# A change to a kernel

A Trainium2 kernel in raw Bass. Each change is traced through the code before it is run; then its result is given, and at the end why.

## The inputs

From the reference program:

~~~python
D_MODEL = 1024
BATCH = 1
SEQ = 256
DEPTH = 2
HEAD_DIM = 64
N_MIXERS = 2
DSW_GROUPS = ((128, 1), (512, 4), (2048, 16))
DSW_N_GROUPS = len(DSW_GROUPS)
DSW_HEADS_PER_GROUP = D_MODEL // (2 * HEAD_DIM)
DSW_HEADS = DSW_N_GROUPS * DSW_HEADS_PER_GROUP
DSW_OUT_WIDTH = DSW_HEADS_PER_GROUP * HEAD_DIM
MOBA_HEADS = D_MODEL // HEAD_DIM
MOBA_BLOCK = 256
MOBA_TOPK = 3
MOBA_Q_CHUNK = 32
D_FF = 4 * D_MODEL
REL_BUCKETS = 32
REL_MAX_DISTANCE = 2048
BIAS_HEADS = max(DSW_HEADS, MOBA_HEADS)
N_A_LAYERS = (DEPTH + 1) // 2
N_B_LAYERS = DEPTH // 2
EPS = 1e-6
NEG = -1e30
SCALE = HEAD_DIM ** -0.5
CTX_LEN = 256
GRID_W = 64
ROPE_THETA = 10000.0
QBLK = 128
A_HEADS = (D_MODEL // 2) // HEAD_DIM
A_KV_HEADS = A_HEADS // 4
A_WIDTH = A_HEADS * HEAD_DIM
B_WIDTH = D_MODEL - A_WIDTH
CONV_WIDTH = 31
AB_IN = A_WIDTH + 2 * A_KV_HEADS * HEAD_DIM + 2 * B_WIDTH
C_HEADS = (D_MODEL // 2) // HEAD_DIM
C_KV_HEADS = C_HEADS // 4
C_WIDTH = C_HEADS * HEAD_DIM
WINDOW = 128
def setup_inputs(seed=0):
    out = dict(first_inputs(seed))
    for name, value in second_inputs(seed + 1).items():
        if name != "x":
            out[name + "_2"] = value
    return out
def setup_inputs(seed=0):
    import zlib
    import numpy as np
    out = dict(_drawn_inputs(seed))
    spreads = {}
    factors = {'norm_mix': 4.647,
     'norm_ffn': 3.232,
     'a_q_gain': 8.0,
     'a_k_gain': 8.0,
     'b_q_gain': 8.0,
     'b_k_gain': 8.0,
     'ctx_2': 3.723,
     'mod_b_2': 2.802,
     'ln1_g_2': 8.0,
     'ln2_g_2': 5.759,
     'q_norm_a_2': 8.0,
     'k_norm_a_2': 8.0,
     'conv_b_2': 8.0,
     'conv_ln_g_2': 8.0,
     'conv_ln_b_2': 8.0,
     'q_norm_c_2': 8.0,
     'k_norm_c_2': 22.826,
     'sink_c_2': 8.0,
     'pool_scale_2': 8.0,
     'rt_grp_b_2': 8.0,
     'rt_exp_b_2': 8.0}
    for name, (base, spread) in spreads.items():
        noise = np.random.default_rng([zlib.crc32(name.encode()), seed]).standard_normal(out[name].shape)
        drawn = base * np.exp(spread * noise) if base else spread * noise
        out[name] = jnp.asarray(drawn.astype(out[name].dtype))
    for name, factor in factors.items():
        out[name] = (out[name] * factor).astype(out[name].dtype)
    return out
~~~

## The kernel

This version passes the check below. Parts that the changes do not touch are left out, as marked.

~~~python
from contextlib import ExitStack
import numpy as np
import concourse.bass as bass
from concourse import mybir
def Record(**fields):
    return type("Record", (), fields)
F32, I32, U32 = mybir.dt.float32, mybir.dt.int32, mybir.dt.uint32
ALU, ACT, AX = mybir.AluOpType, mybir.ActivationFunctionType, mybir.AxisListType.X
P = 128
D = 1024
KD = D // P
SEQ = CTX = 256
HD = 64
SCALE = HD ** -0.5
# ... lines 15 to 52 left out
def shape_constants():
# ... lines 54 to 61 left out
    parts["first"] = np.tile(EG - np.arange(EG), (P, 1))
# ... lines 63 to 69 left out
    col = 0
# ... lines 71 to 122 left out
    def tiles(self, n, trips=1):
# ... lines 124 to 141 left out
def build(nc, ins, out):
    ctx = ExitStack()
    with ctx:
# ... lines 145 to 163 left out
        hx = sb("hx", [P, 2, D])
        xn = sb("xn", [P, 2, D])
# ... lines 166 to 171 left out
        modacc = sb("modacc", [P, 4, BANK])
# ... lines 173 to 178 left out
        PS = ctx.enter_context(nc.psum_tensor("PS", [P, 8, BANK], F32))
# ... lines 180 to 182 left out
        ident = C("ident")
        def area(off, *shape):
            n = int(np.prod(shape))
            assert off + n <= ARENA, (off, n)
            a = arena[:, off:off + n]
            if len(shape) == 2:
                return a.rearrange("p (a b) -> p a b", a=shape[0])
            if len(shape) == 3:
                return a.rearrange("p (a b c) -> p a b c", a=shape[0], b=shape[1])
            return a
        XT = area(0, KD, SEQ + CTX)
# ... lines 194 to 203 left out
        rows_d = dram("rows_d", (SEQ + CTX, 4, D))
        mod_d = dram("mod_d", (2, 2, 6 * D))
        R = Ring()
# ... lines 207 to 230 left out
        T_cd, T_cdo = R.tiles(3), R.tiles(2)
# ... lines 232 to 240 left out
        s_const, s_x, s_half = sem("const_loaded"), sem("x_loaded"), sem("first_weight_half_loaded")
        s_set = sem("silu_zeroed_ones_set")
# ... lines 243 to 251 stand in the diff
                           turned=(s.turned, b.turned + 4),
                           done=[(s.out_act, b.out_act + 4), (s.out_dve, b.out_dve + 4)],
                           read=[(s.norm, b.norm + 2), (s.squares, b.squares + 2)])
        def raw_norm_stage(src, gain, added, order, banks, col, inverse_col):
            rooted = int(order is BY_TOKENS)
            s, b = shared("norm", squares=2, root=rooted, norm=rooted, turned=4, out_act=2, out_dve=2)
            return Record(src=src, gain=gain, added=added, order=order, banks=banks, s=s, b=b,
                          total=small[:, col:col + 2], eps2=small[:, col + 2:col + 4], root=small[:, col + 4:col + 6],
                          inverse=small[:, inverse_col:inverse_col + 2],
# ... lines 261 to 265 left out
        def at(eng, *events):
            for s, v in events:
                eng.wait_ge(s, v)
        def pe_norm(pe, n):
            for t in range(2):
                pe.wait_ge(n.s.norm, n.b.norm + t + 1)
                for k in range(KD):
                    col = (k % 2) * SEQ + t * P
                    mm = pe.transpose(PS[:, n.bank + k // 2, col:col + P], xn[:, t, k * P:(k + 1) * P], ident)
                    if t == 1 and k % 2:
                        mm.then_inc(n.s.turned, 1)
        def pe_raw_turn(pe, n, i):
# ... lines 278 to 282 left out
            mm.then_inc(n.s.turned, 1)
        def act_raw_out(act, n, i):
            t, h = n.order[i]
            act.wait_ge(n.s.turned, n.b.turned + i + 1)
# ... lines 287 to 290 left out
        def dve_raw_out(dve, n, i):
            t, h = n.order[i]
            dve.wait_ge(n.s.turned, n.b.turned + i + 1)
# ... lines 294 to 297 left out
        def act_raw_square(act, n, t):
            for h in range(2):
                at(act, *n.added(t, h))
            act.activation(xn[:, t], n.src[:, t], ACT.Square, accum_out=n.total[:, t:t + 1]).then_inc(n.s.squares, 1)
        def act_raw_root(act, n):
            act.wait_ge(n.s.squares, n.b.squares + 2)
            root(act, n.root, n.total, D).then_inc(n.s.root, 1)
        def dve_raw_scales(dve, n):
# ... lines 306 to 308 left out
            dve.reciprocal(n.inverse, n.root).then_inc(n.s.norm, 1)
# ... lines 310 to 317 left out
        def pe_awake(pe, bank, n):
            for _ in range(n):
                pe.matmul(PS[:, bank, :], ones, const[:, 0:BANK], start=True, stop=True)
        def root(act, dst, total, n, eps=None):
# ... lines 322 to 324 left out
        def act_norm_sums(act, n, tiles=(0, 1)):
            for s, v in n.ready:
                act.wait_ge(s, v)
            for t in tiles:
                act_norm_sum(act, n, t)
        def act_norm_sum(act, n, t):
            act.activation(n.squares[t], n.src[:, t], ACT.Square, accum_out=n.total[:, t:t + 1])\
               .then_inc(n.s.squares, 1)
            act.wait_ge(n.s.squares, n.b.squares + t + 1)
            root(act, n.root[:, t:t + 1], n.total[:, t:t + 1], D).then_inc(n.s.root, 1)
# ... lines 335 to 338 left out
        def dve_norm_rows(dve, n):
            own = own_steps(dve)
            at(dve, *n.ready)
            for t in range(2):
                dve.wait_ge(n.s.root, n.b.root + t + 1)
                own(dve.reciprocal(n.inverse[:, t:t + 1], n.root[:, t:t + 1]))
                own.wait()
                dve.tensor_scalar(xn[:, t], n.src[:, t], n.inverse[:, t:t + 1], None, ALU.mult)\
                   .then_inc(n.s.norm, 1)
        def dve_norm(dve, n, between=None):
            dve_norm_rows(dve, n)
            if between:
                between()
            norm_out(dve, n, 1)
        def tile_done(n, t):
            return [(n.s.out_act, n.b.out_act + 2 * (t + 1)), (n.s.out_dve, n.b.out_dve + 2 * (t + 1))]
        def pe_norm_tile(pe, n, t):
            pe.wait_ge(n.s.norm, n.b.norm + t + 1)
# ... lines 357 to 363 stand in the diff
            at(act, *n.tile_ready[t])
            act_norm_sum(act, n, t)
        def dve_norm_tile(dve, n, t):
            own = own_steps(dve)
# ... lines 368 to 374 stand in the diff
                k = 4 * half + i
                src, dst = PS[:, n.bank + half, i * P:(i + 1) * P], n.dst[:, k, t * P:(t + 1) * P]
                g, b = n.gain[:, k:k + 1], n.shift[:, k:k + 1]
                if half == 0:
                    ins = eng.activation(dst, src, ACT.Identity, scale=g, bias=b)
                else:
                    ins = eng.tensor_scalar(dst, src, g, b, ALU.mult, ALU.add)
                if i % 2:
                    ins.then_inc((n.s.out_act, n.s.out_dve)[half], 1)
        def norm_out(eng, n, half):
            for k in range(4 * half, 4 * half + 4):
                if k % 2 == 0:
                    eng.wait_ge(n.s.turned, n.b.turned + k // 2 + 1)
                src, dst = PS[:, n.bank + k // 2, (k % 2) * SEQ:(k % 2 + 1) * SEQ], n.dst[:, k, :]
                g, b = n.gain[:, k:k + 1], None if n.shift is None else n.shift[:, k:k + 1]
                if half == 0:
                    if b is None:
                        eng.activation(dst, src, ACT.Copy, scale=g).then_inc(n.s.out_act, 1)
                    else:
                        eng.activation(dst, src, ACT.Identity, scale=g, bias=b).then_inc(n.s.out_act, 1)
                elif b is None:
                    eng.tensor_scalar(dst, src, g, None, ALU.mult).then_inc(n.s.out_dve, 1)
                else:
                    eng.tensor_scalar(dst, src, g, b, ALU.mult, ALU.add).then_inc(n.s.out_dve, 1)
        def qkv_stage(src, units, normed, squares, rotated=None, hold=False, raw=None, halves=None):
            n = sum(bool(w.qk) for w in units)
            released = 0 if hold else len({id(w.tile) for w in units})
            s, b = shared("heads", product=len(units) - released, square=n, sum=n,
                          root=n, norm=n, turned=n, out=n, value=sum(w.v is not None for w in units))
            q = Record(src=src, units=units, normed=normed, squares=squares, rotated=rotated,
# ... lines 405 to 412 stand in the diff
                    products += 1
                    unit.done = (s.product, b.product + products)
                unit.free = []
                if unit.qk:
                    unit.n, n_qk = n_qk, n_qk + 1
                    unit.free.append((s.norm, b.norm + n_qk))
                if unit.v is not None:
                    n_v += 1
                    unit.free.append((s.value, b.value + n_v))
            q.qks = [u for u in units if u.qk]
            q.done = [(s.out, b.out + n_qk), (s.value, b.value + n_v)]
            return q
        def unit(tile, t, width=BANK, qk=None, v=None, v_src=0):
# ... lines 426 to 432 stand in the diff
                if split:
                    at(pe, q.halves)
                elif w.first:
# ... lines 436 to 444 stand in the diff
                        if split:
                            tile_full(pe, w.tile)
                    mm = pe.matmul(PS[:, u % 4, 0:w.width], q.src[:, k, w.t * P:(w.t + 1) * P],
                                   w8(w.tile, w.width)[:, k, :], start=(k == 0), stop=(k == KD - 1))
                mm.then_inc(w.done[0], 1)
                if behind and u == 0:
                    behind()
                if waiting:
                    pe_turn_heads(pe, q, waiting)
                waiting = w if w.qk else None
            if between:
                between()
            if waiting:
                pe_turn_heads(pe, q, waiting)
        def quad_stage(raw, single, quads, dst_of, normed, squares, buffers, sums, mixed, t1, t2, halves=None):
# ... lines 460 to 471 left out
            s, b0 = shared("heads", product=first + 5 * n_q, square=n_qk, sum=n_qk, root=n_qk, norm=n_qk,
                           turned=n_qk, out=n_qk, value=n_v)
# ... lines 474 to 505 left out
        def pe_quads(pe, q, behind=None):
# ... lines 507 to 657 left out
        def dve_head_norm(dve, q, w, own, between=None):
# ... lines 659 to 670 left out
            if w.n >= 3:
                dve.wait_ge(q.s.turned, q.b.turned + w.n - 2)
            at(dve, w.done)
            dve.tensor_tensor(q.normed[:, w.n % 3, :].rearrange("p (h d) -> p h d", h=8),
                              w.src.rearrange("p (h d) -> p h d", h=8),
                              stat(3, w.n).unsqueeze(2).to_broadcast([P, 8, HD]), ALU.mult).then_inc(q.s.norm, 1)
# ... lines 677 to 701 left out
        def pe_turn_heads(pe, q, w):
            pe.wait_ge(q.s.norm, q.b.norm + w.n + 1)
            if w.n >= 4:
                pe.wait_ge(q.s.out, q.b.out + w.n - 3)
            for j in range(w.qk.pairs):
# ... lines 707 to 713 stand in the diff
                if w.v is not None:
                    n = w.width - w.v_src
                    src = PS[:, u % 4, w.v_src:w.v_src + n]
                    if q.raw is None:
                        act.copy(w.v, src).then_inc(q.s.value, 1)
                    else:
                        act.activation(w.v, src, ACT.Copy, scale=q.raw.inverse[:, w.t:w.t + 1]).then_inc(q.s.value, 1)
                if w.qk:
                    n = w.qk.n * HD
                    if w.n >= 2:
                        act.wait_ge(q.s.sum, q.b.sum + w.n - 1)
                    act.activation(q.squares[:, w.n % 2, 0:n], PS[:, u % 4, 0:n], ACT.Square)\
                       .then_inc(q.s.square, 1)
                    act.wait_ge(q.s.sum, q.b.sum + w.n + 1)
                    if q.raw is not None and w.n == 0:
                        act.wait_ge(q.raw.s.norm, q.raw.b.norm + 1)
                    root(act, stat(2, w.n)[:, 0:w.qk.n], stat(0, w.n)[:, 0:w.qk.n], HD,
                         None if q.raw is None else q.raw.eps2[:, w.t:w.t + 1]).then_inc(q.s.root, 1)
                if waiting:
# ... lines 733 to 738 stand in the diff
            act.wait_ge(q.s.turned, q.b.turned + w.n + 1)
            src = PS[:, 4 + w.n % 4, 0:w.qk.pairs * P].rearrange("p (a b) -> p a b", a=w.qk.pairs)
            if w.qk.gain is None:
                act.copy(w.qk.dst, src).then_inc(q.s.out, 1)
            else:
                act.activation(w.qk.dst, src, ACT.Copy, scale=w.qk.gain).then_inc(q.s.out, 1)
        def stat(i, n):
            return small[:, 16 + (i * 2 + n % 2) * 8:24 + (i * 2 + n % 2) * 8]
        def dve_qkv(dve, q, between=None):
            own = own_steps(dve)
            for u, w in enumerate(q.units):
                if not w.qk:
                    continue
                h = w.qk.n
                dve.wait_ge(q.s.square, q.b.square + w.n + 1)
                dve.tensor_reduce(stat(0, w.n)[:, 0:h],
                                  q.squares[:, w.n % 2, 0:h * HD].rearrange("p (h d) -> p h d", h=h),
                                  AX, ALU.add).then_inc(q.s.sum, 1)
                dve.wait_ge(q.s.root, q.b.root + w.n + 1)
                own(dve.reciprocal(stat(3, w.n)[:, 0:h], stat(2, w.n)[:, 0:h]))
                own.wait()
                if w.n >= 3:
                    dve.wait_ge(q.s.turned, q.b.turned + w.n - 2)
                at(dve, w.done)
                src = PS[:, u % 4, 0:h * HD].rearrange("p (h d) -> p h d", h=h)
                inv = stat(3, w.n)[:, 0:h].unsqueeze(2).to_broadcast([P, h, HD])
                dst = q.normed[:, w.n % 3, 0:h * w.qk.dup * HD].rearrange("p (h c d) -> p h c d", c=w.qk.dup, d=HD)
                if w.qk.rope is None:
                    for c in range(w.qk.dup):
                        ins = dve.tensor_tensor(dst[:, :, c, :], src, inv, ALU.mult)
                    ins.then_inc(q.s.norm, 1)
                    if between:
                        between(u)
                    continue
                straight, crossed = w.qk.rope
                r = [q.rotated[:, i, 0:h * HD].rearrange("p (h d) -> p h d", h=h) for i in range(3)]
                half = HD // 2
                own(dve.tensor_tensor(r[0], src, inv, ALU.mult))
                own.wait()
                own(dve.tensor_tensor(r[1], r[0], straight.unsqueeze(1).to_broadcast([P, h, HD]), ALU.mult))
                for a, b in ((0, half), (half, 0)):
                    own(dve.tensor_tensor(r[2][:, :, a:a + half], r[0][:, :, b:b + half],
                                          crossed[:, a:a + half].unsqueeze(1).to_broadcast([P, h, half]),
                                          ALU.mult))
                own.wait()
                for c in range(w.qk.dup):
                    ins = dve.tensor_tensor(dst[:, :, c, :], r[1], r[2], ALU.add)
                ins.then_inc(q.s.norm, 1)
                if between:
                    between(u)
        def paired_attention(steps, ready, probs, turned, turned_bank, score_bank, score_bufs, out_bank, biased=True,
# ... lines 790 to 793 left out
            s, b = shared("pairs", scores=n, top=tops, exps=2 * n, sink_gap=n * (sinks is not None),
                          sink_exp=n * (sinks is not None), normed=2 * n, turned=sum(copies),
                          copied=sum(copies), values=n, out=n)
# ... lines 797 to 806 left out
        def pe_pairs(pe, a, between=None):
            s, b0, n = a.s, a.b, len(a.steps)
            at(pe, *a.ready)
            for i in range(n + 2):
                if i < n:
                    if i >= a.score_bufs:
                        at(pe, a.read[i - a.score_bufs])
                    for u, col, lhs, rhs in a.steps[i].scores:
                        w = rhs.shape[-1]
                        bank = a.score_bank(i, u) + col // BANK
# ... lines 817 to 821 left out
                if j >= 0:
# ... lines 823 to 826 left out
                    for m in range(blocks):
                        for u in range(2):
                            col = (u * blocks + m) * P
# ... lines 830 to 834 left out
                if 0 <= j < n:
                    blocks = a.steps[j].width // P
                    for m in range(2 * blocks):
# ... lines 838 to 840 left out
                        bank = m // 4
# ... lines 842 to 851 left out
        def pair_scores(a, i, u):
            bank = a.score_bank(i, u)
            return PS[:, bank:bank + 2, :].rearrange("p a b -> p (a b)")[:, 0:a.steps[i].width]
        def act_pairs(act, a, between=None):
            s, b0, n = a.s, a.b, len(a.steps)
            for i in range(n + 1):
                if i < n:
                    for u in range(2):
                        p = a.probs(i, u)
                        if a.biased:
                            act.wait_ge(s.top, b0.top + 2 * i + u + 1)
                            src, scale = p, -1.0
                        else:
# ... lines 865 to 867 left out
                            src, scale = pair_scores(a, i, u), SCALE
# ... lines 869 to 884 left out
        def dve_pairs(dve, a, between=None):
# ... lines 886 to 902 left out
            def plain_tops(i):
                bank = a.score_bank(i, 0)
# ... lines 905 to 928 left out
        def proj_stage(src, units, ready, temp=None, bank=lambda u: u % 8):
# ... lines 930 to 941 left out
        def pe_proj(pe, x, first=0):
# ... lines 943 to 962 left out
        def dve_proj(dve, x, units=None):
# ... lines 964 to 1081 left out
        def dve_ffn(dve, f, rows=None, tail=None, before_last=None, beside=None):
# ... lines 1083 to 1195 left out
        pr_a = proj_stage(lambda k: ot_a[:, k, :], [
            Record(tile=T_awo[0], t=t, terms=[(k, w4(T_awo[0])[:, k, h * BANK:(h + 1) * BANK]) for k in range(4)],
                    res=hx[:, t, h * BANK:(h + 1) * BANK], gate=None) for h in range(2) for t in range(2)],
# ... lines 1199 to 1220 left out
        pr_b = proj_stage(lambda k: ot_b[:, k, :], [
            Record(tile=T_bwo[h], t=t, terms=[(k, w8(T_bwo[h])[:, k, :]) for k in range(8)],
                    res=hx[:, t, h * BANK:(h + 1) * BANK], gate=None) for h in range(2) for t in range(2)],
# ... lines 1224 to 1250 left out
        def pe_token(pe, m, n):
            t, bank = m.token_order[n], m.token_banks[n % 2]
# ... lines 1253 to 1257 left out
        def act_token(act, m, n):
            s, t, bank = m.s, m.token_order[n], m.token_banks[n % 2]
# ... lines 1260 to 1264 left out
        def pe_moe(pe, m):
# ... lines 1266 to 1342 left out
            def middle(e, M):
                for u, gate, up, dn in ((1, M.gate_a, M.up_a, M.down_a), (0, M.gate_b, M.up_b, M.down_b)):
                    pe.wait_ge(s.xT, b0.xT + e + 1)
                    mid_ready(pe, gate)
                    mid_ready(pe, up)
                    gate_up(u, gate, up, mid_done(gate), mid_done(up))
                    tokens_in(1 - u, MID + 1)
                    pe.wait_ge(s.hT, b0.hT + e)
                    pe.wait_ge(s.y_copied, b0.y_copied + e)
                    mid_ready(pe, dn)
                    down(1 - u, dn, mid_done(dn))
                    hidden_turned(e)
                    e += 1
# ... lines 1356 to 1369 left out
            with pe.If(extra > 0):
                with pe.Fori(0, extra) as i:
# ... lines 1372 to 1378 left out
                    turn_h(o.step)
                    pe.wait_ge(o.step, i * STEPS + H_OUT)
# ... lines 1381 to 1389 stand in the diff
                act.activation(m.gexp[:, t, :], m.logits[:, t, 0:EG], ACT.Exp, bias=m.ngtop[:, t:t + 1],
                               accum_out=m.gsum[:, t:t + 1]).then_inc(s.group_exp, 1)
# ... lines 1392 to 1425 left out
            def middle(M):
                for u, gate, dn in ((1, M.gate_a, M.down_a), (0, M.gate_b, M.down_b)):
                    mid_used(act, gate)
                    swish_gate(u, s.swish)
                    mid_used(act, dn)
                    act.wait_ge(s.y_stored[1 - u], b0.y_stored0 + MID * 16)
                    y_out(1 - u, s.y_copied)
# ... lines 1433 to 1455 left out
            if T == 4:
                act_root_table(act)
# ... lines 1458 to 1466 stand in the diff
                step(ins)
                step.wait()
# ... lines 1469 to 1483 left out
            do(dve.tensor_tensor(m.gmark, m.gmark, over(C("first"), shape, 1), ALU.mult))
# ... lines 1485 to 1586 left out
            def middle(e, M):
                for u, up in ((1, M.up_a), (0, M.up_b)):
                    tokens_out(e + 1, 1 - u)
                    dve.wait_ge(s.swish, b0.swish + e + 1)
                    mid_used(dve, up)
                    hidden(u, s.hidden)
                    dve.wait_ge(s.h_turned, b0.h_turned + e + 1)
                    h_out(s.hT)
                    e += 1
# ... lines 1596 to 1610 left out
                    dve.wait_ge(o.step, i * STEPS + H_TURNED)
                    h_out(o.step)
            if first:
# ... lines 1614 to 1624 stand in the diff
        def router_loads(pool, m):
            pool.dma_start(m.rw[:, :, 0:EG], ins["rt_grp_w_2"][m.l].rearrange("(k p) e -> p k e", p=P))\
                .then_inc(m.s.weights, 16)
# ... lines 1628 to 1633 left out
        def pool_moe(pool, m, beside=None, gates_in=None):
# ... lines 1635 to 1638 left out
            def gather(u, blk, done):
                pool.indirect_dma_start(out=Xg[0:CAP, u, :], out_offset=None, in_=tokens_d,
                                        in_offset=bass.IndirectOffsetOnAxis(ap=m.idx[0:CAP, blk:blk + 1], axis=0),
                                        bounds_check=SEQ + CTX - 1, oob_is_err=False).then_inc(done, 16)
            def scatter(u, blk, done):
                pool.indirect_dma_start(out=half_rows,
                                        out_offset=bass.IndirectOffsetOnAxis(ap=m.row[:, blk:blk + 1], axis=0),
                                        in_=Yo[:, u, :], in_offset=None,
                                        bounds_check=8 * (SEQ + CTX) - 1, oob_is_err=False).then_inc(done, 16)
            half_rows = rows_d.rearrange("t j (h c) -> (t j h) c", h=2)
            pool.wait_ge(s.cleared, b0.cleared + 1)
            for e in range(NE + 4):
# ... lines 1651 to 1667 left out
                if e == NE + 2:
                    pool.wait_ge(s.spare_used, b0.spare_used + len(m.spare))
# ... lines 1670 to 1683 left out
            for u in range(2):
                pool.wait_ge(s.y_stored[u], b0.y_stored0 + NE // 2 * 16)
            pool.sem_inc(s.stored, 1)
# ... lines 1687 to 1693 stand in the diff
        v2 = area(13312, 4, P)
        W2 = 15872
        rope_bufs = dict(normed=area(W2, 3, BANK), squares=area(W2 + 1536, 2, BANK),
                         rotated=xn[:, :, :].rearrange("p a b -> p (a b)")[:, 0:3 * BANK]
# ... lines 1698 to 1701 left out
        gates = area(10240, 2, D)
        probs2 = area(W2, 2, 2, BANK)
        probsT2 = [area(W2 + 2048, 2 * BANK)]
        def shift_of(l, j, which):
            c = l * 96 + j * 48 + 24 * which
            return modT[:, c:c + KD]
        def gain_of(l, j, which):
            c = ((l * 2 + j) * 2 + which) * KD
            return modg[:, c:c + KD]
        second = [Record(l=l) for l in range(2)]
        for L in second:
            l = L.l
            L.s, L.b = shared("layer", rope_loaded=48, rope_ready=6, gate1=16 * (2 - l), gate2=16 * (2 - l))
        s_mod = sems("mod", "rows turned copied gain")
        s_cx = sem("ctx_loaded")
        mod_ready = [(s_mod.copied, 1), (s_mod.gain, 4)]
        L = second[0]
        L.nc = norm_stage(cx, XT[:, :, SEQ:SEQ + CTX], gain_of(0, 1, 0), shift_of(0, 1, 0),
                          [(s_cx, 16)] + mod_ready)
        L.nx = norm_stage(hx, XT[:, :, 0:SEQ], gain_of(0, 0, 0), shift_of(0, 0, 0), f_b.done + mod_ready)
        Tq, Tk = T_ab[0:2]
        def attention_units(Tq, Tk, q_tiles, k_tiles, qg, kg):
            us = []
            for t in q_tiles:
                rope = (rope_tab[:, 0, 0, t * HD:(t + 1) * HD], rope_tab[:, 0, 1, t * HD:(t + 1) * HD]) if t < 2 else None
                us.append(unit(Tq, t, qk=heads(8, qT2[:, :, t * P:(t + 1) * P], rope=rope,
                                               gain=None if rope else vcol(qg))))
            for t in k_tiles:
                rope = (rope_tab[:, 1, 0, t * HD:(t + 1) * HD], rope_tab[:, 1, 1, t * HD:(t + 1) * HD]) if t < 2 else None
                us.append(unit(Tk, t, width=256, qk=heads(2, kT2[:, :, t * P:(t + 1) * P], rope=rope, dup=2,
                                                          gain=None if rope else vcol(kg)), v=v2[:, t, :], v_src=P))
            return us
        L.qc = qkv_stage(XT, attention_units(Tq, Tk, (2, 3), (2, 3), "q_norm_a_2", "k_norm_a_2"), hold=True, **rope_bufs)
        L.q = qkv_stage(XT, attention_units(Tq, Tk, (0, 1), (0, 1), "q_norm_a_2", "k_norm_a_2"), **rope_bufs)
        def grouped_steps(tiles, out, keys_of, bias_of=None):
# ... lines 1737 to 1763 left out
        s_conv = sems("conv", "w_rows w_turned w_ready taps diagonal product evicted part pooled mean centred squared var root inverse scaled out")
        CONV_PE, CONV_POOL, CONV_DVE = 3, 2, 2
# ... lines 1766 to 1770 left out
        L.at = second_attention(grouped_steps(4, ot_ab, lambda t: (0, 512) if t < 2 else (SEQ, SEQ + CTX)),
                                L.qc.done + L.q.done + glu_done, 6, biased=False)
        def out_units(T, *groups):
            return [Record(tile=T[h], t=t, terms=[(k, w8(T[h])[:, k, :]) for k in range(8)],
                            res=(hx, cx)[t // 2][:, t % 2, h * BANK:(h + 1) * BANK],
                            gate=gates[:, t // 2, h * BANK:(h + 1) * BANK])
                    for tiles in groups for t in tiles for h in range(2)]
        L.pr = proj_stage(lambda k: ot_ab[:, k, :] if k < 4 else MT[:, k, :], out_units(T_abo, (2, 3), (0, 1)),
                          L.at.done, temp=area(12288, 2, BANK))
        L.nc2 = norm_stage(cx, XT[:, :, SEQ:SEQ + CTX], gain_of(0, 1, 1), shift_of(0, 1, 1),
                           [(L.pr.s.added, L.pr.b.added + 4)])
# ... lines 1782 to 1793 stand in the diff
        pool_w = area(14848, 4, P)
        pooled = xn[:, :, :].rearrange("p a b -> p (a b)")[:, 0:4 * SEQ].rearrange("p (a b) -> p a b", a=4)
# ... lines 1796 to 1798 left out
        pool_steps, pool_base = shared("quads", mixed=1, copied=1)
        sinks = small[:, 128:144].rearrange("p (s h) -> p s h", s=2)
        s_nsinks = sem("sinks_negated")
        L.at = second_attention(
# ... lines 1803 to 1805 left out
        L.pr = proj_stage(lambda k: MT1[:, k, :], out_units(T_cdo, (0, 1)), L.at.done + [(s_pool.out, 4)],
                          temp=area(12288, 2, BANK))
        L.nx2 = norm_stage(hx, XT[:, :, 0:SEQ], gain_of(1, 0, 1), shift_of(1, 0, 1), L.pr.done, bank=5)
        L.nx2.tile_ready = [[(L.pr.s.added, L.pr.b.added + 2 + 2 * t)] for t in range(2)]
# ... lines 1810 to 1816 left out
        RT = 13568
# ... lines 1818 to 1831 left out
        def moe_stage(l, tiles, T):
# ... lines 1833 to 1858 left out
            n, col = 2 * tiles, [RT]
# ... lines 1860 to 1881 left out
            m.regsf, m.regs = take(OVER + 1), take(OVER + 1, dt=I32)
            assert col[0] <= ARENA, col[0]
# ... lines 1884 to 1892 stand in the diff
        vrows = arena[0:VROWS, 11264:11264 + P]
        table = arena[0:BUCKETS, 11400:11400 + A_HEADS]
# ... lines 1895 to 1911 left out
        def vector_loads(eng, loaded, which):
            for dst, src in vector_rows[which]:
                eng.dma_start(dst, src).then_inc(loaded, 16)
# ... lines 1915 to 1930 left out
        def _(sp):
            def load(tile, src, i=0):
                assert tile.first or isinstance(i, int)
                if tile.first:
                    sp.wait_ge(used[tile.slot], use(tile, i))
# ... lines 1936 to 1941 left out
            def ffn_loads(l, T):
                w1, w2, mw = ins["ffn_w1"][l], ins["ffn_w2"][l], ins["mod_w_2"][l]
                def rows(j):
# ... lines 1945 to 1959 left out
            sp.dma_start(hx[:, :, :], ins["x"][0].rearrange("(t p) d -> p t d", p=P)).then_inc(s_x, 16)
            sp.dma_start(const[:, :], ins["shape_table"]).then_inc(s_const, 16)
# ... lines 1962 to 2037 left out
        def _(pe):
# ... lines 2039 to 2154 left out
            at(pe, *tile_done(L0.nx2, 0))
# ... lines 2156 to 2158 left out
            pe_norm_tile(pe, L0.nx2, 1)
            pe_logits(pe, moes[0], (3,))
            at(pe, *L0.nx2.done)
            pe_logits(pe, moes[0], (1,))
# ... lines 2163 to 2172 stand in the diff
            at(pe, (s_band.table, 16), (s_band.weights, 16))
            for g in range(4):
                for t in range(2):
                    mm = pe.matmul(PS[:, g // 2, (g % 2) * SEQ:(g % 2 + 1) * SEQ],
                                   pooled_in[:, t, g * P:(g + 1) * P], pool_tab[:, t, g, :],
                                   start=(t == 0), stop=(t == 1))
            mm.then_inc(s_pool.mean, 1)
            pe.wait_ge(pool_steps.copied, pool_base.copied + 1)
# ... lines 2181 to 2200 left out
        def _(act):
# ... lines 2202 to 2264 left out
            def pool_parts(first, last):
                for k in range(first, min(last, TAPS)):
                    src = glu[:, CONV_POOL, :, k:k + SEQ]
                    if k == 0:
                        act.activation(conv[:, CONV_POOL], src, ACT.Identity, bias=vcol("conv_b_2", CONV_POOL),
                                       scale=convw[:, CONV_POOL, 0:1]).then_inc(s_conv.part, 1)
# ... lines 2271 to 2273 left out
                    act.activation(parts[k % len(parts)].rearrange("p (s t) -> p s t", s=2), src, ACT.Copy,
                                   scale=convw[:, CONV_POOL, k:k + 1]).then_inc(s_conv.part, 1)
# ... lines 2276 to 2288 left out
            for c in range(4):
                act.wait_ge(s_conv.scaled, c + 1)
                act.activation(MT[:, 4 + c, :], conv2[:, c, :], ACT.Silu, bias=vcol("conv_ln_b_2", c),
                               scale=vcol("conv_ln_g_2", c)).then_inc(s_conv.out, 1)
# ... lines 2293 to 2298 left out
            at(act, L0.nc2.turned)
            act_norm_tile(act, L0.nx2, 0)
            norm_tile_out(act, L0.nx2, 0, 0)
            act_norm_tile(act, L0.nx2, 1)
            spare_load(act, moes[0], "up_b", 1)
            act_token(act, moes[0], 0)
# ... lines 2305 to 2318 stand in the diff
               .then_inc(pool_steps.copied, 1)
            act.wait_ge(pool_steps.mixed, pool_base.mixed + 1)
            for g in range(4):
                act.activation(MT1[:, 4 + g, :], PS[:, 2 + g // 2, (g % 2) * SEQ:(g % 2 + 1) * SEQ], ACT.Copy,
                               scale=vcol("pool_scale_2", g)).then_inc(s_pool.out, 1)
# ... lines 2324 to 2338 left out
        def _(dve):
# ... lines 2340 to 2372 left out
            def modulation(l, bank):
                dve.wait_ge(s_mod.turned, l + 1)
                dve.tensor_copy(modT[:, l * 96:(l + 1) * 96], PS[:, bank, 0:96]).then_inc(s_mod.copied, 1)
                dve.wait_ge(s_mod.copied, l + 1)
                for j in range(2):
                    for which in range(2):
                        sc = l * 96 + j * 48 + 24 * which + 8
                        dve.scalar_tensor_tensor(gain_of(l, j, which), modT[:, sc:sc + KD], 1.0,
                                                 vcol(("ln1_g_2", "ln2_g_2")[which], l * KD, KD), ALU.add, ALU.mult)\
                           .then_inc(s_mod.gain, 1)
# ... lines 2383 to 2403 left out
            def rope_tables(L):
                dve.wait_ge(L.s.rope_loaded, L.b.rope_loaded + 48)
                for v in range(2):
                    gain = rope_gain[:, v, :]
                    tab = rope_tab[:, v, 0, :].rearrange("p (t d) -> p t d", t=2)
                    dve.tensor_tensor(tab, rope_src[:, 0, :].rearrange("p (t d) -> p t d", t=2),
                                      gain.unsqueeze(1).to_broadcast([P, 2, HD]), ALU.mult).then_inc(L.s.rope_ready, 1)
                    tab = rope_tab[:, v, 1, :].rearrange("p (t d) -> p t d", t=2)
                    src = rope_src[:, 1, :].rearrange("p (t d) -> p t d", t=2)
                    for a, b in ((0, HD // 2), (HD // 2, 0)):
                        dve.tensor_tensor(tab[:, :, a:a + HD // 2], src[:, :, a:a + HD // 2],
                                          gain[:, b:b + HD // 2].unsqueeze(1).to_broadcast([P, 2, HD // 2]),
                                          ALU.mult).then_inc(L.s.rope_ready, 1)
# ... lines 2417 to 2432 left out
            def tap(n):
                stream, k, c = 1 - n // (CONV_DVE * TAPS), n // CONV_DVE % TAPS, n % CONV_DVE
                src, dst = glu[:, c, stream, k:k + SEQ], conv[:, c, stream, :]
# ... lines 2436 to 2469 left out
            dve.reciprocal(conv_sq[:, 2, :], conv_sq[:, 1, :]).then_inc(s_conv.inverse, 1)
            dve.wait_ge(s_conv.inverse, 1)
# ... lines 2472 to 2476 left out
            dve_norm_rows(dve, L0.nc2)
            dve_proj(dve, L0.pr, range(4, 6))
            norm_out(dve, L0.nc2, 1)
            at(dve, L0.nc2.turned)
            dve_norm_tile(dve, L0.nx2, 0)
            dve_proj(dve, L0.pr, (6,))
            norm_tile_out(dve, L0.nx2, 0, 1)
# ... lines 2484 to 2500 stand in the diff
            dve_pairs(dve, L1.at)
            dve.wait_ge(L1.s.gate1, L1.b.gate1 + 16)
            dve_proj(dve, L1.pr, range(2))
            dve_norm_tile(dve, L1.nx2, 0)
            dve_proj(dve, L1.pr, (2,))
            norm_tile_out(dve, L1.nx2, 0, 1)
            dve_proj(dve, L1.pr, (3,))
            dve_norm_tile(dve, L1.nx2, 1)
            norm_tile_out(dve, L1.nx2, 1, 1)
            dve_moe(dve, moes[1])
        @block.gpsimd
        def _(pool):
            vector_loads(pool, s_vrows_pool, slice(N_VACT, N_VLOADS))
            pool.wait_ge(s_bsb, 2)
            def bias_store(rows, dst):
                for first in range(0, dst.shape[0], 8):
                    src = bass.AP(tensor=rows.tensor, offset=rows.offset + first * ARENA + P - 1,
                                  ap=[[ARENA, 8], [-1, P], [1, SEQ]])
                    pool.dma_start(dst[first:first + 8], src).then_inc(s_bd, 16)
# ... lines 2520 to 2538 left out
            def mod_rows(l):
                pool.dma_start(modrows[0:96, l, :], mod_d[l].rearrange("j (r c) -> (j r) c", c=P))\
                    .then_inc(s_mod.rows, 16)
# ... lines 2542 to 2550 left out
            def rope_loads(L, q_name, k_name):
                pool.dma_start(rope_src.rearrange("p a b -> p (a b)"), ins["shape_rope"]).then_inc(L.s.rope_loaded, 16)
                for v, name in enumerate((q_name, k_name)):
                    pool.dma_start(rope_gain[:, v, :], ins[name][0:1, :].to_broadcast([P, HD]))\
                        .then_inc(L.s.rope_loaded, 16)
            def gate_loads(L, which, streams, sem):
                c = slice((3 * which + 2) * D, (3 * which + 3) * D)
                for j in range(streams):
                    pool.dma_start(gates[:, j, :], mod_d[L.l, j:j + 1, c].to_broadcast([P, D])).then_inc(sem, 16)
            at(pool, *pr_b.done)
            pool.dma_start(cx, ins["ctx_2"][0].rearrange("(t p) d -> p t d", p=P)).then_inc(s_cx, 16)
# ... lines 2562 to 2600 left out
~~~

## The check

Each version is built for the chip and then run in the instruction-level simulator with its race detector on. The run must end, and the outputs must be finite and agree with the reference within bounds. A version can fail by a data race, a semaphore race, a deadlock, NaN or inf, wrong values, a read of memory that it has not written, or a refusal by the build. The simulator fills memory that was never written with NaN and refuses most reads of bytes that still belong to an earlier tile.

## Change 1, to the kernel above

~~~diff
--- before.py
+++ after.py
@@ -243,9 +243,10 @@
         s_own = sem("vector_own_step")
         s_vrows, s_vT, s_vec, s_silu = sem("vec_rows_loaded"), sem("vec_then_bias_rows_turned"), sem("vec_ready"), sem("silu_ready")
         s_diag, s_bsb, s_bd = sem("diag_loaded"), sem("bias_rows_ready"), sem("bias_stored")
-        def norm_stage(src, dst, gain, shift, ready, bank=0, col=0, spare=None):
+        def norm_stage(src, dst, gain, shift, ready, rows=None, bank=0, col=0, spare=None):
             s, b = shared("norm", squares=2, root=2, norm=2, turned=4, out_act=4, out_dve=4)
             return Record(src=src, dst=dst, gain=gain, shift=shift, ready=ready, s=s, b=b, bank=bank,
+                           rows=xn if rows is None else rows,
                            squares=[xn[:, t] if spare is None else spare for t in range(2)],
                            total=small[:, col:col + 2], root=small[:, col + 4:col + 6],
                            inverse=small[:, col + 6:col + 8],
@@ -357,7 +358,7 @@
             if t:
                 at(pe, *tile_done(n, t - 1))
             for k in range(KD):
-                mm = pe.transpose(PS[:, n.bank + k // 4, (k % 4) * P:(k % 4 + 1) * P], xn[:, t, k * P:(k + 1) * P], ident)
+                mm = pe.transpose(PS[:, n.bank + k // 4, (k % 4) * P:(k % 4 + 1) * P], n.rows[:, t, k * P:(k + 1) * P], ident)
                 if k % 4 == 3:
                     mm.then_inc(n.s.turned, 1)
         def act_norm_tile(act, n, t):
@@ -368,7 +369,7 @@
             dve.wait_ge(n.s.root, n.b.root + t + 1)
             own(dve.reciprocal(n.inverse[:, t:t + 1], n.root[:, t:t + 1]))
             own.wait()
-            dve.tensor_scalar(xn[:, t], n.src[:, t], n.inverse[:, t:t + 1], None, ALU.mult).then_inc(n.s.norm, 1)
+            dve.tensor_scalar(n.rows[:, t, :], n.src[:, t], n.inverse[:, t:t + 1], None, ALU.mult).then_inc(n.s.norm, 1)
         def norm_tile_out(eng, n, t, half):
             eng.wait_ge(n.s.turned, n.b.turned + 2 * t + half + 1)
             for i in range(4):
@@ -405,8 +406,8 @@
                         s=s, b=b, raw=raw, halves=halves)
             products = n_qk = n_v = 0
             for u, unit in enumerate(units):
-                unit.first = u == 0 or units[u - 1].tile is not unit.tile
-                unit.last = not hold and (u == len(units) - 1 or units[u + 1].tile is not unit.tile)
+                unit.first = all(w.tile is not unit.tile for w in units[:u])
+                unit.last = not hold and all(w.tile is not unit.tile for w in units[u + 1:])
                 if unit.last:
                     unit.done = (used[unit.tile.slot], unit.tile.first + 1)
                 else:
@@ -426,7 +427,7 @@
             return Record(tile=tile, t=t, width=width, qk=qk, v=v, v_src=v_src)
         def heads(n, dst, gain=None, rope=None, dup=1):
             return Record(n=n, dst=dst, gain=gain, rope=rope, dup=dup, pairs=n * dup // 2)
-        def pe_qkv(pe, q, between=None, behind=None):
+        def pe_qkv(pe, q, between=None, behind=None, ahead=None, middle=None):
             waiting = None
             for u, w in enumerate(q.units):
                 split = u == 0 and q.halves is not None
@@ -436,9 +437,13 @@
                     tile_full(pe, w.tile)
                 if u >= 4:
                     at(pe, *q.units[u - 4].free)
+                if ahead:
+                    ahead(u)
                 if q.raw is not None and u < 2:
                     at(pe, *(q.raw.done if u else q.raw.first))
                 for k in range(KD):
+                    if k == KD // 2 and u == 0 and middle:
+                        middle()
                     if k == KD // 2 and u == 0 and q.raw is not None:
                         pe_raw_turn(pe, q.raw, 2)
                         pe_raw_turn(pe, q.raw, 3)
@@ -707,7 +712,7 @@
                 mm = pe.transpose(PS[:, 4 + w.n % 4, j * P:(j + 1) * P], q.normed[:, w.n % 3, j * P:(j + 1) * P],
                                   ident)
             mm.then_inc(q.s.turned, 1)
-        def act_qkv(act, q):
+        def act_qkv(act, q, between=None):
             waiting = []
             for u, w in enumerate(q.units):
                 at(act, w.done)
@@ -733,6 +738,8 @@
                     act_heads_out(act, q, waiting.pop())
                 if w.qk:
                     waiting.append(w)
+                if between:
+                    between(u)
             if waiting:
                 act_heads_out(act, q, waiting.pop())
         def act_heads_out(act, q, w):
@@ -1381,9 +1388,10 @@
                     pe.wait_ge(o.down_full, (i + 1) * 16)
                     down(0, dn, o.down)
                     pe.wait_ge(o.step, i * STEPS + Y_COPIED)
-        def combine_order(T):
+        def combine_order(tiles):
+            return range(tiles)
             return (2, 3, 0, 1)[4 - T:] if T == 4 else (0, 1)
-        def act_moe(act, m):
+        def act_moe(act, m, after=None):
             s, b0, T = m.s, m.b, m.tiles
             act.wait_ge(s.group_top, b0.group_top + 1)
             for t in range(T):
@@ -1458,9 +1466,11 @@
             act.wait_ge(s.weights_ready, b0.weights_ready + 1)
             for n, t in enumerate(combine_order(T)):
                 act.wait_ge(s.fetched[n], (b0.fetched0, b0.fetched2)[n // 2] + 16)
-                act.activation(fetched[:, n, 0, :], fetched[:, n, 0, :], ACT.Copy, scale=m.wts[:, 0, t:t + 1])\
+                act.activation(fetched[n][:, 0, :], fetched[n][:, 0, :], ACT.Copy, scale=m.wts[:, 0, t:t + 1])\
                    .then_inc(s.weighted, 1)
-        def dve_moe(dve, m, first=None, after=None):
+                if after:
+                    after(n)
+        def dve_moe(dve, m, first=None, ahead=None, after=None):
             s, b0, T, n = m.s, m.b, m.tiles, 2 * m.tiles
             step = own_steps(dve)
             def do(ins):
@@ -1614,11 +1624,13 @@
                 first()
             dve.wait_ge(second[m.l].s.gate2, second[m.l].b.gate2 + 16 * (T // 2))
             for n, t in enumerate(combine_order(T)):
-                res, rows = (hx, cx)[t // 2][:, t % 2, :], fetched[:, n]
+                res, rows = (hx, cx)[t // 2][:, t % 2, :], fetched[n]
                 dve.wait_ge(s.weighted, b0.weighted + n + 1)
                 do(dve.scalar_tensor_tensor(rows[:, 1, :], rows[:, 1, :], m.wts[:, 1, t:t + 1], rows[:, 0, :],
                                             ALU.mult, ALU.add))
                 do(dve.tensor_tensor(rows[:, 1, :], rows[:, 1, :], gates[:, t // 2, :], ALU.mult))
+                if ahead:
+                    ahead(n)
                 dve.tensor_tensor(res, res, rows[:, 1, :], ALU.add).then_inc(s.combined, 1)
                 if after:
                     after(n)
@@ -1687,7 +1699,7 @@
         def fetch_rows(sp, m):
             sp.wait_ge(m.s.stored, m.b.stored + 1)
             for n, t in enumerate(combine_order(m.tiles)):
-                sp.dma_start(fetched[:, n, :, :], rows_d[t * P:(t + 1) * P, 0:2, :]).then_inc(m.s.fetched[n], 16)
+                sp.dma_start(fetched[n], rows_d[t * P:(t + 1) * P, 0:2, :]).then_inc(m.s.fetched[n], 16)
         cx = area(8192, 2, D)
         qT2 = area(10240, 4, SEQ + CTX)
         kT2 = area(12288, 2, SEQ + CTX)
@@ -1782,12 +1794,12 @@
         L.nx2 = norm_stage(hx, XT[:, :, 0:SEQ], gain_of(0, 0, 1), shift_of(0, 0, 1), L.pr.done)
         L.nx2.tile_ready = [[(L.pr.s.added, L.pr.b.added + 6 + 2 * t)] for t in range(2)]
         L = second[1]
-        L.nc = norm_stage(cx, XT[:, :, SEQ:SEQ + CTX], gain_of(1, 1, 0), shift_of(1, 1, 0), [])
-        L.nx = norm_stage(hx, XT[:, :, 0:SEQ], gain_of(1, 0, 0), shift_of(1, 0, 0), [], bank=4, col=8,
-                          spare=area(12544, D))
+        L.nc = norm_stage(cx, XT[:, :, SEQ:SEQ + CTX], gain_of(1, 1, 0), shift_of(1, 1, 0), [], bank=4,
+                          spare=area(12544, D), rows=area(4096, 2, D))
+        L.nx = norm_stage(hx, XT[:, :, 0:SEQ], gain_of(1, 0, 0), shift_of(1, 0, 0), [], bank=4, col=8)
         pooled_in = area(7168, 2, BANK)
         units = attention_units(T_cd[0], T_cd[1], (0, 1), (0, 1, 2, 3), "q_norm_c_2", "k_norm_c_2")
-        units += [unit(T_cd[2], t, v=pooled_in[:, t, :]) for t in range(2)]
+        units[4:4] = [unit(T_cd[2], t, v=pooled_in[:, t, :]) for t in range(2)]
         L.q = qkv_stage(XT, units, **rope_bufs)
         band = area(6144, 2, BANK)
         pool_tab = area(8192, 2, len(POOLS), SEQ)
@@ -1884,9 +1896,11 @@
             return m
         moes = [moe_stage(0, 4, T_moe[0]),
                 moe_stage(1, 2, T_moe[1])]
-        second[1].nc.ready = [(moes[0].s.combined, moes[0].b.combined + 2), (s_mod.copied, 2), (s_mod.gain, 8)]
-        second[1].nx.ready = moes[0].done
-        fetched = area(0, 4, 2, D)
+        combined = [[(moes[0].s.combined, moes[0].b.combined + n + 1)] for n in range(4)]
+        second[1].nx.tile_ready = [combined[0] + [(s_mod.copied, 2), (s_mod.gain, 8)], combined[1]]
+        second[1].nc.tile_ready = combined[2:4]
+        fetched = [area(19352, 2, D), modacc[:, :, :].rearrange("p (a b) c -> p a (b c)", a=2), area(4096, 2, D),
+                   area(6144, 2, D)]
         modrows = modacc[:, 0, 0:2 * P].rearrange("p (a b) -> p a b", a=2)
         convrows = modacc[0:TAPS, 1, :]
         s_out = sem("out_stored")
@@ -2163,10 +2177,23 @@
             for n in range(1, 4):
                 pe_token(pe, moes[0], n)
             pe_moe(pe, moes[0])
-            pe_norm(pe, L1.nc)
-            pe_norm(pe, L1.nx)
-            at(pe, *L1.nx.done)
-            pe_qkv(pe, L1.q)
+            at(pe, *L1.nx.tile_ready[0])
+            pe_awake(pe, 0, 3)
+            pe_norm_tile(pe, L1.nx, 0)
+            pe_awake(pe, 0, 2)
+            def x_then_ctx(u):
+                if u == 0:
+                    at(pe, *tile_done(L1.nx, 0))
+                elif u == 1:
+                    at(pe, *L1.nx.done)
+                elif u == 4:
+                    pe.wait_ge(L1.q.s.out, L1.q.b.out + 2)
+                    pe_norm_tile(pe, L1.nc, 0)
+                elif u == 5:
+                    pe_norm_tile(pe, L1.nc, 1)
+                elif u == 6:
+                    at(pe, *L1.nc.done)
+            pe_qkv(pe, L1.q, ahead=x_then_ctx, middle=lambda: pe_norm_tile(pe, L1.nx, 1))
             at(pe, *L1.q.done)
             pe_pairs(pe, L1.at)
             at(pe, *L1.at.done)
@@ -2305,14 +2332,20 @@
             norm_tile_out(act, L0.nx2, 1, 0)
             for n in range(1, 4):
                 act_token(act, moes[0], n)
-            act_moe(act, moes[0])
-            act_norm_sums(act, L1.nc)
-            act.wait_ge(moes[0].s.combined, moes[0].b.combined + 3)
-            act_norm_sum(act, L1.nx, 0)
-            norm_out(act, L1.nc, 0)
-            act_norm_sums(act, L1.nx, tiles=(1,))
-            norm_out(act, L1.nx, 0)
-            act_qkv(act, L1.q)
+            def first_sum(n):
+                if n == 1:
+                    act_norm_tile(act, L1.nx, 0)
+            act_moe(act, moes[0], after=first_sum)
+            norm_tile_out(act, L1.nx, 0, 0)
+            act_norm_tile(act, L1.nx, 1)
+            norm_tile_out(act, L1.nx, 1, 0)
+            def ctx_beside(u):
+                if u == 0:
+                    act_norm_tile(act, L1.nc, 0)
+                    act_norm_tile(act, L1.nc, 1)
+                elif u in (3, 4):
+                    norm_tile_out(act, L1.nc, u - 3, 0)
+            act_qkv(act, L1.q, between=ctx_beside)
             act_pairs(act, L1.at)
             act.wait_ge(s_pool.mean, 1)
             act.copy(pooled.rearrange("p a b -> p (a b)"), PS[:, 0:2, :].rearrange("p a b -> p (a b)"))\
@@ -2484,17 +2517,25 @@
             dve_proj(dve, L0.pr, (7,))
             dve_norm_tile(dve, L0.nx2, 1)
             norm_tile_out(dve, L0.nx2, 1, 1)
+            def rows_ahead(n):
+                if n == 1:
+                    dve_norm_tile(dve, L1.nx, 0)
             def norms_beside(n):
-                if n == 2:
-                    dve_norm_rows(dve, L1.nc)
-            dve_moe(dve, moes[0], first=lambda: rope_tables(L1), after=norms_beside)
-            at(dve, L1.nc.turned)
-            dve_norm_rows(dve, L1.nx)
-            norm_out(dve, L1.nc, 1)
-            norm_out(dve, L1.nx, 1)
+                if n == 1:
+                    norm_tile_out(dve, L1.nx, 0, 1)
+                    dve_norm_tile(dve, L1.nx, 1)
+                elif n == 2:
+                    norm_tile_out(dve, L1.nx, 1, 1)
+            dve_moe(dve, moes[0], first=lambda: rope_tables(L1), ahead=rows_ahead, after=norms_beside)
             dve.wait_ge(L1.s.rope_ready, L1.b.rope_ready + 6)
-            at(dve, L1.nx.turned)
-            dve_qkv(dve, L1.q)
+            def ctx_beside(u):
+                if u == 0:
+                    dve_norm_tile(dve, L1.nc, 0)
+                    dve_norm_tile(dve, L1.nc, 1)
+                elif u == 3:
+                    norm_tile_out(dve, L1.nc, 0, 1)
+                    norm_tile_out(dve, L1.nc, 1, 1)
+            dve_qkv(dve, L1.q, between=ctx_beside)
             dve.wait_ge(s_band.sinks, 16)
             dve.tensor_scalar(sinks[:, 1, :], sinks[:, 0, :], -1.0, None, ALU.mult).then_inc(s_nsinks, 1)
             dve.wait_ge(s_nsinks, 1)
~~~

### Trace

1. Hunks in order.
- `norm_stage` gains `rows` (default `xn`).
- `pe_norm_tile` and `dve_norm_tile` use `n.rows`.
- `unit.first/last` scan all units.
- `pe_qkv` gains `ahead` and `middle`; `act_qkv` gains `between`.
- `combine_order` returns `range(tiles)`.
- `act_moe` and `dve_moe` gain callbacks, and `fetched` becomes a list.
- L1.nc: bank 4, squares at `area(12544, D)`, rows at `area(4096,2,D)`. L1.nx: bank 4, col 8, `xn`.
- Units for `T_cd[2]` move to positions 4 and 5.
- `tile_ready` comes from `combined`; `fetched` goes to 19352, `modacc`, 4096 and 6144.
- The PE, ACT and DVE streams of layer 1 are reordered: x first, ctx inside qkv.

2. `combine_order`: the second `return` names `T`, which is not a parameter, but it is unreachable. The printed callers pass `T` or `m.tiles`, so 4 gives 0,1,2,3 and 2 gives 0,1. With `fetched0`/`fetched2` picked by `n // 2`, the bases are unchanged.

3. Does unit bookkeeping still count right? Units: 0,1 on `T_cd[0]`, 2,3 on `T_cd[1]`, 4,5 on `T_cd[2]`, 6,7 on `T_cd[1]`. `first` is true at 0, 2, 4; `last` at 1, 5, 7. So `released` = 3, and `product=8-3=5` matches units 0,2,3,4,6. Under the old neighbour test unit 3 would have released `T_cd[1]` early; the new scan prevents that. Head indices n: 0,1,2,3 at u 0..3, then 4,5 at u 6,7. Values: u=2..7, six, in ACT order.

4. Does the MoE tail deadlock? ACT emits `weighted` 1 and 2, then `after(1)` runs `act_norm_tile(nx,0)`, waiting `combined[0]`. DVE posts combined 1 after weighted 1, so that is met. DVE at n=1 waits weighted 2 (already posted), does its two `do` steps, then `ahead(1)` waits `root` +1 from ACT. ACT waits nothing from n=1 there. ACT goes on to weighted 3 and 4, then `norm_tile_out(nx,0,0)`. DVE posts combined 2, then `norm_tile_out(nx,0,1)` waits turned +2 from PE. PE needs norm +1, posted in `ahead`. DVE's `dve_norm_tile(nx,1)` waits root +2; ACT gets there after its half-0 output and `combined[1]`. No edge runs backwards.

5. PE, unit 0. `ahead(0)` waits `tile_done(nx,0)`: out_act +2, out_dve +2; each `norm_tile_out` posts twice (i=1,3). At k=4 `middle` runs `pe_norm_tile(nx,1)` into banks 4,5 while the unit's sum stays open in bank 0. The Trainium skill's PSUM page says a start flag clears only the bank it writes, so the open sum in bank 0 survives. `pe_awake(pe,0,…)` writes bank 0 before unit 0 restarts it, on one engine and in order; its first run follows combined 1, hence `stored`, so earlier readers of bank 0 are done. u=1 waits `L1.nx.done`, which needs DVE's `norm_tile_out(nx,1,1)` after n=2 and ACT's before `act_qkv`. Both are ahead of anything those engines take from unit 1.

6. Do banks 4,5 collide with head turns? Turns use `4 + w.n % 4`. Turn 0 (bank 4) is issued at u=1, after nx.done. Turn 1 (bank 5) comes at u=2 and turn 2 (bank 6) at u=3. At u=4, PE waits `out` +2, so ACT has read banks 4 and 5; then nc tile 0 goes there, and turn 3 uses bank 7. At u=5 nc tile 1 waits `tile_done(nc,0)`. At u=6 `nc.done`; turn 4 (bank 4) comes at u=7, turn 5 (bank 5) at the end. Bank 4 is read by ACT and bank 5 by DVE, so those do not meet either.

7. Deadlock through the ctx pieces? DVE `between(0)` waits nc roots 1 and 2. ACT reaches them after unit 0's root, which needs sum +1, posted earlier by DVE. DVE `between(3)` waits nc turned 2, then 4. Turned 2 needs PE at u=4, with out +2 posted by ACT at u=1,2. Turned 4 needs PE u=5, which needs turn 3 (norm +4, posted before `between(3)`) and tile_done(nc,0): ACT's half at its u=3 and DVE's own half already done. ACT u=4 copies the value of unit 4, pops head 3, then does nc tile 1. PE u=6 then gets out_act +4 and out_dve +4. Non-qk units skip DVE's `between` by `continue`, but it acts only at 0 and 3. No cycle appears.

8. nc squares, 12544..13568, lie over `kT2` (12288..13312) and `v2` tiles 0,1 (13312..13568). Could they erase keys? They are written in ACT's `between(0)`. `v2[0]` is written at ACT u=2 and keys of n=2 at u=3, all on ACT later, and `act_norm_sum` waits its own `squares` count. The junk precedes the data.

9. `xn`: nx tile 0 and 1 pass through it; `rotated` is `xn` flat 0..1535, written by DVE in unit 0 after `w.done`, which follows the transposes of tile 1 in PE order. nc now lies at 4096..6144, outside it. That range is also `fetched[2]`, last read by DVE's own combine at n=2 before DVE writes nc rows. `pooled_in` (7168..8192) over `fetched[3]` is written by ACT at u=4 and u=5, after DVE's head norms that follow n=3.

10. `qT2` is 10240..12288, the same bytes as `gates`. ACT writes heads 0 at its u=1 after turned, after DVE's norm of unit 0, after combine n=3 has waited out its `do` on gates. Ordered.

11. ACT's first head square writes 17408..17920 with only tile 0 and tile 1 of x behind it. DVE may still be at n=2 or n=3, reading `m.wts[:, 1, t]`. Previously qkv followed all combines. Is `m.wts` in that range? Its `take` stands in left-out lines; nothing printed places it there. This stays open.

12. `fetched[0]` 19352..21400 is held by the arena assert; its neighbours are left out. `fetched[1]` in `modacc` shares `modrows`/`convrows`; the turn of layer 1's rows is left out. `XT` at 0..4096 no longer holds fetched rows, which is why x outputs may land during combines 2,3. The load of `pool_tab` over cx (8192..10240) has its wait left out; if it named nx rather than nc, the order swap would expose cx. Nothing shown says so.

13. New operands: `n.rows[:, t, :]` is [P,1024], and the `modacc` rearrangement gives [P,2,1024]; both are legal SBUF operands for DMA, ACT and DVE. Columns 0..7 and 8..15 of `small` stay apart, and `stat` begins at 16.

14. Weighing: every printed wait closes. The riskiest new access is nc's transposes into banks 4,5 inside qkv, closed by `pe.wait_ge(L1.q.s.out, L1.q.b.out + 2)` and `at(pe, *L1.nc.done)`. What remains is possible overlap in unseen placements, chiefly the head squares against the routing weights, which would be a race. The forecast is a pass.

Verdict before the run: it passes the check (chance of passing: 67 in 100).

### Result

The version deadlocked.

~~~text
DeadlockException: Deadlock detected!
simulate(): machine quiescent with 53 timeline(s) still parked — deadlock:
  core 0 I-10818: parked on SemWait { wait: SyncWait { sync_type: semaphore, id: 232, ant_name: Some("moe_combined"), wait_mode: sem_ge_imm, wait_value: Some(4), wait_reg: None }, receive_overhead_ns: 8 }
  core 0 I-4507: parked on SemWait { wait: SyncWait { sync_type: semaphore, id: 126, ant_name: Some("norm_norm"), wait_mode: sem_ge_imm, wait_value: Some(13), wait_reg: None }, receive_overhead_ns: 29 }
  core 0 I-6655: parked on SemWait { wait: SyncWait { sync_type: semaphore, id: 124, ant_name: Some("norm_squares"), wait_mode: sem_ge_imm, wait_value: Some(19), wait_reg: None }, receive_overhead_ns: 8 }
[cut]
~~~

## Trying a fix

PE is parked on `norm_norm` 13 and the wait for `norm_squares` 19 is ACT's own wait inside `act_norm_sum`. All norm stages draw from one running set of counts through `shared("norm", ...)`, so a base follows the order in which stages are created. In `second[1]`, `L.nc` is created before `L.nx`, hence `L.nx` starts two squares, two roots and two norms later. The change makes the engines run `L1.nx` first. With bases 18 and 12 for `L.nx`, its first tile waits for 19 and 13, but only 16 and 10 were posted, and its square makes 17. ACT never posts the root, DVE stops in `rows_ahead(1)` before the second combine, so `moe_combined` never reaches 4. The repair must give the bases in running order. Swapping the two creations does this for all six counts; moving the engines' calls back would undo the change.

~~~diff
--- before.py
+++ after.py
@@ -1795,7 +1795,7 @@
         L.nx2.tile_ready = [[(L.pr.s.added, L.pr.b.added + 6 + 2 * t)] for t in range(2)]
         L = second[1]
+        L.nx = norm_stage(hx, XT[:, :, 0:SEQ], gain_of(1, 0, 0), shift_of(1, 0, 0), [], bank=4, col=8)
         L.nc = norm_stage(cx, XT[:, :, SEQ:SEQ + CTX], gain_of(1, 1, 0), shift_of(1, 1, 0), [], bank=4,
                           spare=area(12544, D), rows=area(4096, 2, D))
-        L.nx = norm_stage(hx, XT[:, :, 0:SEQ], gain_of(1, 0, 0), shift_of(1, 0, 0), [], bank=4, col=8)
         pooled_in = area(7168, 2, BANK)
         units = attention_units(T_cd[0], T_cd[1], (0, 1), (0, 1, 2, 3), "q_norm_c_2", "k_norm_c_2")
~~~

With `L.nx` created first, its squares start at 16 and its norms at 10, so its tile waits name counts that its own steps post, and `L.nc` follows from 18 and 12 on all three engines. The sum of the counts is unchanged, so `L.nx2` keeps its bases. The risk left is a race that the deadlock hid: ACT's first head squares at 17408, beside the routing weights still read by the last combines, whose placement is left out. A pass is more likely. Chance of passing: 80 in 100.

The patched version passed the check.

The run confirms that creating `L.nx` before `L.nc` removes the deadlock, and that the race feared at 17408 did not show in the simulator; the patched version was not run on a chip. The patch cures the fault, adds no wait and gives up nothing of the change, since x still runs first and ctx inside `act_qkv` and `dve_qkv`. No other printed place needs mending.

## Why change 1 failed

The definition of `shared` is left out. The counts 13 and 19 in the messages, and the patch that passed, bear out that it hands out bases in creation order. The waits are absolute, so the engines must post each count in the order of the stages' bases, and here that is the order of creation. Before the change, `L1.nc` was both created and run first, which kept the two orders equal. A chip would hang too, as ACT waits on a count nobody can raise (not run).

The trace in hindsight. Step 4 is where the trace fails. It ran the MoE tail with relative values, "waits `root` +1 from ACT", and ended "No edge runs backwards." It assumed that the counter stood at `L1.nx`'s base when that stage began. Step 5 did likewise with "out_act +2" and step 7 with "nc roots 1 and 2", and step 8 passed over the fatal line: "`act_norm_sum` waits its own `squares` count".

Step 1 noted both stage definitions and the reordering, but no step asked which stage `shared` numbered first. The printed `L.nc = norm_stage(...)` above `L.nx = norm_stage(...)`, set beside `act_norm_tile(act, L1.nx, 0)` inside `first_sum`, showed it. Step 14's "every printed wait closes" falls with it.

The unit bookkeeping in step 3 recounts correctly, and the patched version needed no change there.

To carry over. When a change reorders stages that take bases from a shared cumulative semaphore, check that the engines still post each count in the order of the stages' bases, which here follow creation. In the trace, write the awaited and posted counts as absolute values rather than offsets from each stage's base.
